# Split w_in weights saved to DRAM in the first token block and reloaded, already split, for the later blocks

A Trainium2 kernel in Tile, reviewed for correctness before it was run.

## The reference

~~~python
import jax, jax.numpy as jnp
from jax import lax
import numpy as np
D_MODEL = 1024
BATCH = 1
SEQ = 2048
DEPTH = 1
DEC_BATCH = 8
DEC_SEQ = 16
PAST_LEN = 1024
CHUNK = 64
D_MIX = D_MODEL
D_POOL = D_MIX // 4
D_GMLP = (D_MIX - D_POOL) // 2
D_CONV = D_MIX - D_POOL - D_GMLP
POOL_WINDOWS = (2, 4, 8, 16)
N_POOL_GROUPS = len(POOL_WINDOWS)
POOL_GROUP = D_POOL // N_POOL_GROUPS
POOL_CTX = max(POOL_WINDOWS) - 1
GMLP_CHUNK = 128
GMLP_HEADS = 4
GMLP_HEAD_DIM = D_GMLP // GMLP_HEADS
CONV_WIDTH = 31
CONV_CTX = CONV_WIDTH - 1
COL_SIZES = (D_POOL, D_POOL, D_GMLP, D_GMLP, D_GMLP, D_CONV, D_CONV, D_CONV)
D_IN = sum(COL_SIZES)
SPLITS = tuple(int(s) for s in np.cumsum(COL_SIZES)[:-1])
ALPHA = (2 * DEPTH) ** 0.25
BETA = (8 * DEPTH) ** -0.25
LN_EPS = 1e-5
kernel_name = 'hybrid_pool_gmlp_conformer_stream_step'
def layer_norm(x, g, b):
    xf = x.astype(jnp.float32)
    mu = jnp.mean(xf, axis=-1, keepdims=True)
    xc = xf - mu
    var = jnp.mean(xc * xc, axis=-1, keepdims=True)
    y = xc * lax.rsqrt(var + LN_EPS) * g.astype(jnp.float32) + b.astype(jnp.float32)
    return y.astype(x.dtype)
def pool_mixer(ext, a, pos0, pool_w, pool_scale):
    B, T, _ = a.shape
    cs = jnp.cumsum(ext.astype(jnp.float32), axis=1)
    cs = jnp.pad(cs, ((0, 0), (1, 0), (0, 0)))
    pos = pos0 + jnp.arange(T)
    af = a.astype(jnp.float32)
    diffs = []
    for g, w in enumerate(POOL_WINDOWS):
        sl = slice(g * POOL_GROUP, (g + 1) * POOL_GROUP)
        s = cs[:, POOL_CTX + 1:POOL_CTX + 1 + T, sl] - cs[:, POOL_CTX + 1 - w:POOL_CTX + 1 - w + T, sl]
        cnt = jnp.minimum(w, pos + 1).astype(jnp.float32)
        diffs.append(s / cnt[None, :, None] - af[..., sl])
    d = jnp.stack(diffs, axis=2)
    y = jnp.einsum('btgc,gce->btge', d, pool_w.astype(jnp.float32)).reshape(B, T, D_POOL)
    return (y * pool_scale.astype(jnp.float32)).astype(a.dtype)
def spatial_mix(v, w_s, b_s):
    B, T, _ = v.shape
    nc = -(-T // GMLP_CHUNK)
    pad = nc * GMLP_CHUNK - T
    vp = jnp.pad(v, ((0, 0), (0, pad), (0, 0))).reshape(B, nc, GMLP_CHUNK, GMLP_HEADS, GMLP_HEAD_DIM)
    mask = jnp.tril(jnp.ones((GMLP_CHUNK, GMLP_CHUNK), dtype=bool))
    wm = jnp.where(mask[None], w_s, jnp.zeros_like(w_s))
    z = jnp.einsum('hts,bnshc->bnthc', wm, vp) + jnp.transpose(b_s)[:, :, None]
    return z.reshape(B, nc * GMLP_CHUNK, D_GMLP)[:, :T]
def conformer_tail(ext, conv_w, conv_b, ln_g, ln_b, pw_w, pw_b):
    y = lax.conv_general_dilated(ext, conv_w[:, None, :].astype(ext.dtype), (1,), 'VALID',
                                 dimension_numbers=('NWC', 'WIO', 'NWC'),
                                 feature_group_count=D_CONV) + conv_b
    y = jax.nn.silu(layer_norm(y, ln_g, ln_b))
    return jnp.einsum('btc,ce->bte', y, pw_w) + pw_b
def mixer_layer(x, pool_left, conv_left, pos0, w_in, pool_w, pool_scale, gmlp_ln_g, gmlp_ln_b,
                gmlp_w, gmlp_b, conv_w, conv_b, conv_ln_g, conv_ln_b, conv_pw_w, conv_pw_b,
                w_out, b_out, ln_g, ln_b):
    h = jnp.einsum('btd,de->bte', x, w_in)
    a, g_a, u, v, g_b, c1, c2, g_c = jnp.split(h, SPLITS, axis=-1)
    pool_ext = jnp.concatenate([pool_left.astype(a.dtype), a], axis=1)
    y_a = pool_mixer(pool_ext, a, pos0, pool_w, pool_scale)
    v_n = layer_norm(v, gmlp_ln_g, gmlp_ln_b)
    y_b = u * spatial_mix(v_n, gmlp_w, gmlp_b)
    c = c1 * jax.nn.sigmoid(c2)
    conv_ext = jnp.concatenate([conv_left.astype(c.dtype), c], axis=1)
    y_c = conformer_tail(conv_ext, conv_w, conv_b, conv_ln_g, conv_ln_b, conv_pw_w, conv_pw_b)
    mixed = jnp.concatenate([jax.nn.silu(g_a) * y_a, jax.nn.silu(g_b) * y_b,
                             jax.nn.silu(g_c) * y_c], axis=-1)
    out = jnp.einsum('bte,ed->btd', mixed, w_out) + b_out
    x_new = layer_norm(ALPHA * x + out, ln_g, ln_b)
    return x_new, pool_ext[:, -POOL_CTX:], conv_ext[:, -CONV_CTX:], v_n
def setup_inputs(seed: int = 0) -> dict:
    key = jax.random.key(seed)
    ks = jax.random.split(key, 24)
    f32 = jnp.float32
    nrm = lambda k, s, sc: (jax.random.normal(k, s, f32) * sc)
    return {
        'x_prompt': nrm(ks[0], (BATCH, SEQ, D_MODEL), 1.0),
        'x_sample': nrm(ks[1], (DEC_BATCH, DEC_SEQ, D_MODEL), 1.0),
        'state_pool': nrm(ks[2], (DEPTH, DEC_BATCH, POOL_CTX, D_POOL), 1.0),
        'state_conv': nrm(ks[3], (DEPTH, DEC_BATCH, CONV_CTX, D_CONV), 0.5),
        'w_in': nrm(ks[4], (DEPTH, D_MODEL, D_IN), D_MODEL ** -0.5),
        'pool_w': nrm(ks[5], (DEPTH, N_POOL_GROUPS, POOL_GROUP, POOL_GROUP), POOL_GROUP ** -0.5),
        'pool_scale': 1.0 + nrm(ks[6], (DEPTH, D_POOL), 0.02),
        'gmlp_ln_g': 1.0 + nrm(ks[7], (DEPTH, D_GMLP), 0.02),
        'gmlp_ln_b': nrm(ks[8], (DEPTH, D_GMLP), 0.02),
        'gmlp_w': nrm(ks[9], (DEPTH, GMLP_HEADS, GMLP_CHUNK, GMLP_CHUNK), GMLP_CHUNK ** -0.5),
        'gmlp_b': 1.0 + nrm(ks[10], (DEPTH, GMLP_HEADS, GMLP_CHUNK), 0.02),
        'conv_w': nrm(ks[11], (DEPTH, CONV_WIDTH, D_CONV), CONV_WIDTH ** -0.5),
        'conv_b': nrm(ks[12], (DEPTH, D_CONV), 0.02),
        'conv_ln_g': 1.0 + nrm(ks[13], (DEPTH, D_CONV), 0.02),
        'conv_ln_b': nrm(ks[14], (DEPTH, D_CONV), 0.02),
        'conv_pw_w': nrm(ks[15], (DEPTH, D_CONV, D_CONV), D_CONV ** -0.5),
        'conv_pw_b': nrm(ks[16], (DEPTH, D_CONV), 0.02),
        'w_out': nrm(ks[17], (DEPTH, D_MIX, D_MODEL), BETA * D_MIX ** -0.5),
        'b_out': nrm(ks[18], (DEPTH, D_MODEL), 0.02),
        'ln_g': 1.0 + nrm(ks[19], (DEPTH, D_MODEL), 0.02),
        'ln_b': nrm(ks[20], (DEPTH, D_MODEL), 0.02),
    }
def reference(x_prompt, x_sample, state_pool, state_conv, w_in, pool_w, pool_scale, gmlp_ln_g,
              gmlp_ln_b, gmlp_w, gmlp_b, conv_w, conv_b, conv_ln_g, conv_ln_b, conv_pw_w,
              conv_pw_b, w_out, b_out, ln_g, ln_b):
    Bp = x_prompt.shape[0]
    hp, hs = x_prompt, x_sample
    pool_p, conv_p, pool_s, conv_s, v_s = [], [], [], [], []
    for l in range(DEPTH):
        params = (w_in[l], pool_w[l], pool_scale[l], gmlp_ln_g[l], gmlp_ln_b[l], gmlp_w[l], gmlp_b[l],
                  conv_w[l], conv_b[l], conv_ln_g[l], conv_ln_b[l], conv_pw_w[l], conv_pw_b[l],
                  w_out[l], b_out[l], ln_g[l], ln_b[l])
        zp = jnp.zeros((Bp, POOL_CTX, D_POOL), hp.dtype)
        zc = jnp.zeros((Bp, CONV_CTX, D_CONV), hp.dtype)
        hp, np_pool, np_conv, _ = mixer_layer(hp, zp, zc, 0, *params)
        pool_p.append(np_pool)
        conv_p.append(np_conv)
        hs, ns_pool, ns_conv, ns_v = mixer_layer(hs, state_pool[l], state_conv[l], PAST_LEN, *params)
        pool_s.append(ns_pool)
        conv_s.append(ns_conv)
        v_s.append(ns_v)
    new_pool_prompt = jnp.stack(pool_p)
    new_conv_prompt = jnp.stack(conv_p)
    new_pool_sample = jnp.stack(pool_s)
    new_conv_sample = jnp.stack(conv_s)
    new_gmlp_v_sample = jnp.stack(v_s)
    return (hp, hs, new_pool_prompt, new_conv_prompt, new_pool_sample, new_conv_sample, new_gmlp_v_sample)
_first_inputs = setup_inputs
def setup_inputs(seed=0):
    import zlib
    import numpy as np
    out = dict(_first_inputs(seed))
    spreads = {}
    factors = {'pool_scale': 8.0,
     'gmlp_ln_g': 2.816,
     'gmlp_ln_b': 2.975,
     'gmlp_b': 8.0,
     'conv_b': 8.0,
     'conv_ln_g': 8.0,
     'conv_ln_b': 8.0,
     'conv_pw_b': 8.0,
     'b_out': 3.542,
     'ln_g': 2.834,
     'ln_b': 2.949}
    for name, (base, spread) in spreads.items():
        noise = np.random.default_rng([zlib.crc32(name.encode()), seed]).standard_normal(out[name].shape)
        drawn = base * np.exp(spread * noise) if base else spread * noise
        out[name] = __import__('jax').numpy.asarray(drawn.astype(out[name].dtype))
    for name, factor in factors.items():
        out[name] = (out[name] * factor).astype(out[name].dtype)
    return out
_narrow_inputs = setup_inputs
def setup_inputs(seed=0):
    out = dict(_narrow_inputs(seed))
    wider = {'pool_scale': 6.86,
     'gmlp_ln_g': 3.17,
     'gmlp_ln_b': 3.17,
     'gmlp_b': 4.73,
     'conv_ln_g': 7.03,
     'conv_ln_b': 7.61,
     'conv_pw_b': 5.08,
     'ln_g': 3.18,
     'ln_b': 3.19}
    for name, times in wider.items():
        mean = out[name].mean()
        out[name] = (mean + times * (out[name] - mean)).astype(out[name].dtype)
    return out
_drawn_inputs = setup_inputs
def setup_inputs(seed=0):
    import zlib
    import numpy as np
    out = dict(_drawn_inputs(seed))
    spreads = {}
    factors = {}
    for name, (base, spread) in spreads.items():
        noise = np.random.default_rng([zlib.crc32(name.encode()), seed]).standard_normal(out[name].shape)
        drawn = base * np.exp(spread * noise) if base else spread * noise
        out[name] = __import__('jax').numpy.asarray(drawn.astype(out[name].dtype))
    for name, factor in factors.items():
        out[name] = (out[name] * factor).astype(out[name].dtype)
    return out
~~~

## The kernel before

This version passed the check below.

Parts that the change does not touch are left out, as marked.

~~~python
import heapq
from contextlib import ExitStack
import concourse.bass as bass
import concourse.tile as tile
from concourse import mybir
from concourse._compat import with_exitstack
from concourse.masks import make_identity
F32 = mybir.dt.float32
F32R = mybir.dt.float32r
AF = mybir.ActivationFunctionType
ALU = mybir.AluOpType
D = 1024
P = 128
KT = D // P
SEQ = 2048
NB, TS = 8, 16
NTILE = SEQ // P + 1
POOLC, CONVC = 15, 30
TAPS = 31
ALPHA = 2.0 ** 0.25
EPS = 1e-5
COL = {"a": 0, "ga": 256, "u": 512, "v": 896, "gb": 1280, "c1": 1664, "c2": 2048, "gc": 2432}
GROUPS = [
# ... lines 24 to 32 left out
BLOCKS = [list(range(0, 6)), list(range(6, 12)), list(range(12, 17))]
TMAX = 768
RING, STAGE = 6, 4
TAILQ = 9
START = 6.0
WARM = 8
STEP = 3.9
CST = {}
# ... lines 41 to 45 left out
NCST = _n
def splits(total):
# ... lines 48 to 50 left out
    for i in range(n):
        w = -(-(tiles - t) // (n - i))
        out.append((t * P, w * P))
        t += w
    return out
@with_exitstack
def encoder_kernel(ctx: ExitStack, tc: tile.TileContext, a):
    nc = tc.nc
    PS = bass.MemoryType.PSUM
    const = ctx.enter_context(tc.tile_pool(name="const", bufs=1))
    core = ctx.enter_context(tc.tile_pool(name="core", bufs=1))
    psm = ctx.enter_context(tc.tile_pool(name="psm", bufs=6, space=PS))
    pst = ctx.enter_context(tc.tile_pool(name="pst", bufs=2, space=PS))
    dram = ctx.enter_context(tc.tile_pool(name="dram", bufs=1, space=bass.MemoryType.DRAM))
    ctx.enter_context(tc.manual_schedule())
    class Clock:
        pe = START
        dve = 0.0
        seq = 0
    events, fill = [], []
    def after(us, fn):
        Clock.seq += 1
        heapq.heappush(events, (Clock.pe + us, Clock.seq, fn))
    def run_fill():
        while fill and Clock.dve < Clock.pe - 0:
            fill.pop(0)[1]()
    def drain(tag=None):
        while fill and (tag is None or any(t == tag for t, _ in fill)):
            fill.pop(0)[1]()
    def poll(us):
        Clock.pe += us
        while events and events[0][0] <= Clock.pe:
            heapq.heappop(events)[2]()
        run_fill()
    def flush():
        while events:
            heapq.heappop(events)[2]()
    class Vector:
        def __getattr__(self, name):
            fn = getattr(nc.vector, name)
            def call(*args, **kw):
                size = kw["in_"] if name.startswith("bn") else kw["out"] if "out" in kw else args[0]
                n = 1
                for d in size.shape[1:]:
                    n *= d
                over = 0.13 if name == "scalar_tensor_tensor" else 0.07
                Clock.dve += over + 1.05 * n / (1920 if name == "tensor_scalar" else 960)
                return fn(*args, **kw)
            return call
    vec = Vector()
    warm = const.tile([P, 1], F32, name="warm")
    nc.vector.memset(warm, 0.0)
    nc.scalar.activation(out=warm, in_=warm, func=AF.Silu)
    mhalf = const.tile([P, 1], F32, name="mhalf")
    nc.gpsimd.memset(mhalf, -0.5)
    onec = const.tile([P, 1], F32, name="onec")
    nc.gpsimd.memset(onec, 1.0)
    eps = const.tile([P, 1], F32, name="eps")
    nc.gpsimd.memset(eps, EPS)
    ring = {}
    def split(hi, lo, src, then=None):
        nc.scalar.copy(hi, src)
        def low():
            vec.tensor_tensor(out=lo, in0=src, in1=hi.bitcast(F32), op=ALU.subtract)
            if then is not None:
                then()
        if ring.get("ready"):
            after(1.0, low)
        else:
            low()
    def stage():
        return core.tile([P, TMAX], F32, tag="stage", bufs=STAGE, name="stage")
    class Piece:
        def __init__(self, key, src, cols):
            self.key, self.n, self.cols = key, src.shape[1], cols
            self.st = stage()[:, :self.n * cols].rearrange("p (k c) -> p k c", k=self.n)
            nc.sync.dma_start(out=self.st, in_=src)
        def split(self, then=None):
            hi = core.tile([P, 2, 384], F32R, tag="whi", bufs=RING, name="whi")
            lo = core.tile([P, 2, 384], F32R, tag="wlo", bufs=RING, name="wlo")
            split(hi[:, :self.n, :self.cols], lo[:, :self.n, :self.cols], self.st, then)
            ring.setdefault(self.key, []).append((hi, lo))
    def wslice(key, k, c0, n):
        hi, lo = ring[key][k // 2]
        return hi[:, k % 2, c0:c0 + n], lo[:, k % 2, c0:c0 + n]
    def mm3(outs, kdim=KT, hook=None):
        for k in range(kdim):
            for ps, lhs, rhs in outs:
                lh, ll = lhs(k)
                rh, rl = rhs(k)
                nc.tensor.matmul(ps, lh, rh, start=(k == 0), stop=False)
                nc.tensor.matmul(ps, lh, rl, start=False, stop=False)
                nc.tensor.matmul(ps, ll, rh, start=False, stop=(k == kdim - 1))
            if hook is not None:
                hook(k)
            poll(sum(3 * (o[0].shape[-1] / 2400 + 0.0025) for o in outs))
        Clock.dve = max(Clock.dve, Clock.pe)
    gofs = []
    o = 0
    for g in GROUPS:
        gofs.append(o)
        o += len(g) * P * KT
    def w_in(key, g):
        w = len(GROUPS[g]) * P
        v = a["w_in"][:, gofs[g]:gofs[g] + KT * w].rearrange("p (k c) -> p k c", k=KT)
        return [lambda k0=k0: Piece(key, v[:, k0:k0 + 2, :], w) for k0 in range(0, KT, 2)]
    xhi = [None] * (KT // 2)
    xlo = [None] * (KT // 2)
    class XRow:
        def __init__(self, b, k, mid=None):
            self.k, self.T = k, len(BLOCKS[b]) * P
            t0 = BLOCKS[b][0] * P
            self.st = stage()[:, :self.T]
            src = a["xT"][k * P:(k + 1) * P, t0:t0 + self.T]
            if mid is None:
                nc.sync.dma_start(out=self.st, in_=src)
            else:
                nc.sync.dma_start(out=self.st[:, :384], in_=src[:, :384])
                mid()
                nc.sync.dma_start(out=self.st[:, 384:], in_=src[:, 384:])
        def split(self, then=None, halves=False):
            kp, h = divmod(self.k, 2)
            if h == 0:
                xhi[kp] = core.tile([P, 2, TMAX], F32R, tag=f"xhi{kp}", name=f"xhi{kp}")
                xlo[kp] = core.tile([P, 2, TMAX], F32R, tag=f"xlo{kp}", name=f"xlo{kp}")
            for t in (slice(0, 384), slice(384, self.T)) if halves else (slice(0, self.T),):
                split(xhi[kp][:, h, t], xlo[kp][:, h, t], self.st[:, t], then)
    def xslice(k, t0, n):
        return xhi[k // 2][:, k % 2, t0:t0 + n], xlo[k // 2][:, k % 2, t0:t0 + n]
    wz = const.tile([P, 512], mybir.dt.bfloat16, name="wz")
    nc.gpsimd.memset(wz, 0.0)
    wps = pst.tile([P, 512], F32, tag="tr", name="wps")
    for _ in range(WARM):
        nc.tensor.matmul(wps, wz[:, 0:P], wz, start=True, stop=True)
    wg = w_in((0, 0), 0)
    wv = a["w_in"][:, 0:KT * 384].rearrange("p (k c) -> p k c", k=KT)
    w0 = stage().rearrange("p (k c) -> p k c", k=2)
    whi0 = core.tile([P, 2, 384], F32R, tag="whi", bufs=RING, name="whi")
    wlo0 = core.tile([P, 2, 384], F32R, tag="wlo", bufs=RING, name="wlo")
    ring[0, 0] = [(whi0, wlo0)]
    rows = []
    for k in range(2):
        rows.append(XRow(0, k, lambda k=k: nc.sync.dma_start(out=w0[:, k, :], in_=wv[:, k, :])))
    w1 = wg[1]()
    for k in range(2):
        nc.vector.tensor_copy(whi0[:, k, :], w0[:, k, :])
        nc.vector.tensor_tensor(out=wlo0[:, k, :], in0=w0[:, k, :], in1=whi0[:, k, :].bitcast(F32),
                                op=ALU.subtract)
        rows[k].split(halves=True)
    w1.split()
    for k in range(2, KT, 2):
        rows = [XRow(0, k), XRow(0, k + 1)]
        if k < 6:
            w1 = wg[k // 2 + 1]()
        for r in rows:
            r.split()
        if k < 6:
            w1.split()
    cst = const.tile([P, NCST], F32, name="cst")
    nc.sync.dma_start(out=cst, in_=a["cst"])
    def C(name, j=0, n=1):
        return cst[:, CST[name][0] + j:CST[name][0] + j + n]
    ident = const.tile([P, P], F32, name="ident")
    make_identity(nc, ident)
    ones = const.tile([P, P], F32R, name="ones")
    nc.scalar.activation(out=ones, in_=ident, func=AF.Identity, scale=0.0, bias=onec)
    onef = ones.bitcast(F32)
    cw = const.tile([P, 3 * TAPS], F32, name="cw")
    nc.vector.tensor_scalar_mul(cw, C("cw", 0, 3 * TAPS), 0.5)
    cp = ctx.enter_context(tc.tile_pool(name="convp", bufs=1))
    tmp_cm = tc.tile_pool(name="tmp", bufs=1, reuse_waits="tile")
    tmp = tmp_cm.__enter__()
    vg = tmp.tile([P, 384], F32, name="vg")
    vb = tmp.tile([P, 384], F32, name="vb")
    wss = tmp.tile([P, 4, P], F32, name="wss_c")
    wst = [tmp.tile([P, 4, P], F32R, name=f"wst{x}") for x in ("hi", "lo")]
    pw = [tmp.tile([P, 2, P], F32R, name=f"poolw{x}") for x in ("hi", "lo")]
    nc.gpsimd.memset(wss, 0.0)
    def load_v():
        nc.sync.dma_start(out=vg, in_=a["gmlp_ln_g"].partition_broadcast(P))
        nc.sync.dma_start(out=vb, in_=a["gmlp_ln_b"].partition_broadcast(P))
        w = raw("wst0", 4)
        nc.sync.dma_start(out=w, in_=a["gw"])
        after(10, lambda: keep_lower(w))
        after(14, lambda: split(*wst, w))
    def raw(name, n):
        return tmp.tile([P, TMAX // P, 384], F32, tag="wide", name=name).rearrange(
            "p a b -> p (a b)")[:, :n * P].rearrange("p (n t) -> p n t", t=P)
    def load_pool():
        w = raw("pw0", 2)
        nc.gpsimd.memset(w, 0.0)
        for j in range(2):
            for h in range(2):
                r = slice(h * 64, h * 64 + 64)
                nc.sync.dma_start(out=w[r, j, r], in_=a["pool_w"][2 * j + h])
        after(8, lambda: split(*pw, w))
    def load_small():
        for i in range(NB):
            r = slice(i * TS, (i + 1) * TS)
            nc.sync.dma_start(out=wss[r, :, r], in_=a["gw"][0:TS, :, 0:TS])
    def keep_lower(w):
        nc.gpsimd.affine_select(out=w, in_=w, compare_op=ALU.is_ge, fill=0.0, base=0,
                                pattern=[[0, 4], [1, P]], channel_multiplier=-1)
    after(12, load_pool)
    after(24, load_v)
    after(130, load_small)
    after(145, lambda: keep_lower(wss))
    mixd = [dram.tile([P, D], F32, name=f"mix{i}") for i in range(NTILE)]
    stored = {}
    def store(q, j, src):
        nc.sync.dma_start(out=mixd[q][:, j * P:j * P + src.shape[1]], in_=src)
        stored[q] = stored.get(q, 0) + src.shape[1]
    halo_a = const.tile([P, 2, POOLC], F32, name="halo_a")
    halo_c = const.tile([P, 3, CONVC], F32, name="halo_c")
    nc.gpsimd.memset(halo_a, 0.0)
    nc.gpsimd.memset(halo_c, 0.0)
    exts = cp.tile([P, 3, NB, CONVC + TS], F32, name="cexts")
    aexts = tmp.tile([P, 2, NB, POOLC + TS], F32, name="aexts")
    def load_states():
        for j in range(3):
            nc.sync.dma_start(out=exts[:, j, :, 0:CONVC], in_=a["state_conv"][j * P:(j + 1) * P])
        for j in range(2):
            nc.sync.dma_start(out=aexts[:, j, :, 0:POOLC], in_=a["state_pool"][j * P:(j + 1) * P])
    def double_states():
        nc.gpsimd.tensor_scalar(exts[:, :, :, 0:CONVC], exts[:, :, :, 0:CONVC], 2.0, 0.0,
# ... lines 276 to 278 left out
    def stats(src, npiece, nm, then):
        st = const.tile([P, npiece, 6], F32, tag=f"st{npiece}", bufs=4, name=nm + "st")
        for i in range(npiece):
            vec.bn_stats(out=st[:, i, :], in_=src(i))
        mv = const.tile([P, 2], F32, tag="mv", bufs=4, name=nm + "mv")
        vec.bn_aggr(out=mv, in_=st.rearrange("p a b -> p (a b)"))
# ... lines 285 to 288 left out
    def rstd(mv, nm):
        rs = const.tile([P, 1], F32, tag="rs", bufs=4, name=nm + "rs")
        nc.gpsimd.tensor_scalar(rs, mv[:, 1:2], 1.0, EPS, op0=ALU.mult, op1=ALU.add)
        nc.gpsimd.tensor_tensor(out=rs, in0=rs, in1=mhalf, op=ALU.pow)
        nm_ = const.tile([P, 1], F32, tag="nm", bufs=4, name=nm + "nm")
        nc.gpsimd.tensor_scalar(nm_, mv[:, 0:1], rs, -1.0, op0=ALU.mult, op1=ALU.mult)
        return rs, nm_
    def normalise(out, src, rs, nm_):
        nc.scalar.activation(out=out, in_=src, func=AF.Identity, scale=rs, bias=nm_)
    pwhi = const.tile([P, 3, 384], F32R, name="pwhi")
    pwlo = const.tile([P, 3, 384], F32R, name="pwlo")
    def load_pw():
        st = [stage()[:, :384] for _ in range(3)]
        for k in range(3):
            nc.sync.dma_start(out=st[k], in_=a["conv_pw_w"][k * P:(k + 1) * P, :])
        for k in range(3):
            split(pwhi[:, k, :], pwlo[:, k, :], st[k])
    conv_state = {}
    def prompt_width(b):
        return min(len(BLOCKS[b]), SEQ // P - BLOCKS[b][0]) * P
    def c_in(b, todo, wkey, hook=None):
        T, Tp = len(BLOCKS[b]) * P, prompt_width(b)
        runs, pss = [], {}
        for what, j, c0 in todo:
            if what == "c2":
                drain(j)
                ext = cp.tile([P, CONVC + TMAX], F32, tag=f"cext{j}", name=f"cext{j}")
                conv_state[(b, "ext", j)] = ext
                nc.gpsimd.tensor_copy(ext[:, 0:CONVC], halo_c[:, j, :])
            for t0, n in splits(T):
                ps = psm.tile([P, 512], F32, tag="mm", name="ps_c")
                pss[(what, j, t0)] = ps
                runs.append((ps[:, :n], lambda k, c0=c0: wslice(wkey, k, c0, P),
                             lambda k, t0=t0, n=n: xslice(k, t0, n)))
        if len(todo) > 1:
            mm3(runs)
        for what, j, c0 in todo:
            ext = conv_state[(b, "ext", j)]
            for t0, n in splits(T):
                if len(todo) == 1:
                    mm3([runs.pop(0)], hook=hook if t0 > 0 else None)
                ps = pss[(what, j, t0)]
                m = max(min(n, Tp - t0), 0)
                pieces = []
                if m > 0:
                    pieces.append((ext[:, CONVC + t0:CONVC + t0 + m], ps[:, :m]))
                if m < n:
                    pieces.append((exts[:, j, :, CONVC:], ps[:, m:n].rearrange("p (b t) -> p b t", b=NB)))
                for e, p in pieces:
                    if what == "c2":
# ... lines 339 to 342 left out
            if what == "c1":
                nc.gpsimd.tensor_copy(halo_c[:, j, :], ext[:, Tp:Tp + CONVC])
                if conv_state.get("held") is None:
                    conv(b, j)
                else:
                    conv_state["held"].append(lambda j=j: conv(b, j))
    def conv(b, j):
        T, Tp = len(BLOCKS[b]) * P, prompt_width(b)
        ext = conv_state[(b, "ext", j)]
        acc = cp.tile([P, TMAX], F32, tag=f"acc{j}", name=f"acc{j}")
        conv_state[(b, "acc", j)] = acc
        parts = [(acc[:, 0:Tp], lambda k: ext[:, k:k + Tp])]
        if T > Tp:
            parts.append((acc[:, Tp:T].rearrange("p (b t) -> p b t", b=NB),
                          lambda k: exts[:, j, :, k:k + TS]))
        def tap(k, out, src):
            w = cw[:, j * TAPS + k:j * TAPS + k + 1]
            if k == 0:
                vec.tensor_scalar(out, src(k), w, C("cb", j), op0=ALU.mult, op1=ALU.add)
            else:
                vec.scalar_tensor_tensor(out=out, in0=src(k), scalar=w, in1=out, op0=ALU.mult, op1=ALU.add)
        for k in range(TAPS):
            for out, src in parts:
                fill.append((j, lambda k=k, out=out, src=src: tap(k, out, src)))
        if T > Tp:
            def states():
                ns = cp.tile([P, 384], F32, tag="s", bufs=2, name="ncs")[:, :(1 + NB) * CONVC]
                ns = ns.rearrange("p (i t) -> p i t", t=CONVC)
                nc.scalar.mul(ns[:, 0, :], ext[:, Tp:Tp + CONVC], 0.5)
                nc.scalar.mul(ns[:, 1:, :], exts[:, j, :, TS:TS + CONVC], 0.5)
                nc.sync.dma_start(out=a["o_conv_p"][j * P:(j + 1) * P], in_=ns[:, 0, :])
                nc.sync.dma_start(out=a["o_conv_s"][j * P:(j + 1) * P], in_=ns[:, 1:, :])
            after(90, states)
    def c_gate(b, todo, wkey, hook=None):
        T = len(BLOCKS[b]) * P
        runs = []
        for j, c0 in todo:
            if j == 0:
                conv_state[(b, "sg")] = cp.tile([P, 3, TMAX], F32, tag="sgc", name="sgc")
            for t0, n in splits(T):
                ps = psm.tile([P, 512], F32, tag="mm", name="ps_gc")
                runs.append((ps[:, :n], lambda k, c0=c0: wslice(wkey, k, c0, P),
                             lambda k, t0=t0, n=n: xslice(k, t0, n)))
        if len(todo) > 1:
            mm3(runs, hook=hook)
        sg = conv_state[(b, "sg")]
        for j, c0 in todo:
            for t0, n in splits(T):
                r = runs.pop(0)
                if len(todo) == 1:
                    mm3([r], hook=hook if t0 > 0 else None)
                nc.scalar.activation(out=sg[:, j, t0:t0 + n], in_=r[0], func=AF.Silu)
    def tail_steps(b):
        st = {}
        def add3(x, y, name):
            s = cp.tile([P, 384], F32, tag="s", bufs=2, name=name)[:, :x.shape[1]]
# ... lines 399 to 401 left out
        def sums(i, t0, n):
            x = [conv_state[(b, "acc", j)][:, t0:t0 + n] for j in range(3)]
            x = add3(x[0], x[1:], "csum")
            hi = cp.tile([P, 384], F32R, tag=f"shi{i}", name="shi")[:, :n]
            lo = cp.tile([P, 384], F32R, tag=f"slo{i}", name="slo")[:, :n]
            split(hi, lo, x)
            st["sum", i] = (hi, lo)
        def centre(i, t0, n):
            ps = pst.tile([P, 384], F32, tag="tr", name="ps_mean")[:, :n]
            for x, first in zip(st["sum", i], (True, False)):
                nc.tensor.matmul(ps, ones, x, start=first, stop=not first)
            def go():
                sq = cp.tile([P, 3, 384], F32, tag="mixs", name="csq")
# ... lines 415 to 423 left out
        def variance(i, t0, n):
            ps = pst.tile([P, 384], F32, tag="tr", name="ps_var")
# ... lines 426 to 433 left out
            v = const.tile([P, 3], F32, tag="cvar", bufs=2, name="cvar")[:, :nt]
            rb = cp.tile([P, 384], F32, tag="s", bufs=2, name="crs").rearrange("p (i t) -> p i t", t=P)
# ... lines 436 to 444 left out
        def scale(i, t0, n):
            ps = pst.tile([P, 384], F32, tag="tr", name="ps_rstd")
# ... lines 447 to 452 left out
        def gate(t0, n, j):
            s = cp.tile([P, 384], F32, tag="s", bufs=2, name="s")
            hi = cp.tile([P, 384], F32R, tag=f"shi{j}", name="shi")
            lo = cp.tile([P, 384], F32R, tag=f"slo{j}", name="slo")
# ... lines 457 to 460 left out
        def pointwise(t0, n, j):
            nt = n // P
            if j == 0:
                st["m", t0] = cp.tile([P, 3, 3, P], F32, tag="mixs", bufs=1, name="mixs")
            m = st["m", t0]
            sg = conv_state[(b, "sg")]
            ps = psm.tile([P, 512], F32, tag="mm", name="ps_pw")
# ... lines 468 to 477 left out
        d = cp.tile([P, 3, TMAX], F32, tag="dc", name="dc")
# ... lines 479 to 504 left out
    def b_v(b, wkey, hook=None):
        tiles = BLOCKS[b]
        zb = tmp.tile([P, TMAX // P, 384], F32, tag="wide", name="zb")
        b_state[b] = zb
        i = 0
        while i < len(tiles):
            run = [q for q in tiles[i:i + 3] if q < NTILE - 1] or [tiles[i]]
            sample = run[0] == NTILE - 1
            if len(run) > 1:
                vn = tmp.tile([P, 3, 384], F32, tag="vn", bufs=2, name="vn")
            else:
                vn = tmp.tile([P, 384], F32, tag="yb", bufs=2, name="vn1").rearrange("p (r c) -> p r c", r=1)
            for r, q in enumerate(run):
                ps = psm.tile([P, 512], F32, tag="mm", name="ps_v")
# ... lines 519 to 530 left out
            def mix(h, i=i, n=len(run), vn=vn, sample=sample):
                c = slice(h * 96, (h + 1) * 96)
                if n == 3:
                    v = [tmp.tile([P, 384], F32R, tag=x, bufs=2, name=x)[:, :n * 96]
# ... lines 535 to 540 left out
                def product():
                    ps = psm.tile([P, 512], F32, tag="mm", name="ps_z")
# ... lines 543 to 552 left out
    def b_gate(b, wkey, hook=None):
        zb = b_state[b]
        for i in range(len(BLOCKS[b])):
            ps = psm.tile([P, 512], F32, tag="mm", name="ps_gb")
            mm3([(ps[:, :384], lambda k: xslice(k, i * P, P), lambda k: wslice(wkey, k, 0, 384))],
                hook=hook if i == len(BLOCKS[b]) - 1 else None)
            sg = tmp.tile([P, 384], F32, tag="sg", bufs=4, name="sgb")
# ... lines 560 to 562 left out
    def b_u(b, wkey, hook=None):
        zb = b_state[b]
        for i, q in enumerate(BLOCKS[b]):
            ps = psm.tile([P, 512], F32, tag="mm", name="ps_u")
            mm3([(ps[:, :384], lambda k: xslice(k, i * P, P), lambda k: wslice(wkey, k, 0, 384))],
                hook=hook if i == len(BLOCKS[b]) - 1 else None)
            def out(ps=ps, i=i, q=q):
                yb = tmp.tile([P, 384], F32, tag="yb", bufs=2, name="yb")
                vec.tensor_tensor(out=yb, in0=ps[:, :384], in1=zb[:, i, :], op=ALU.mult)
                def turn():
                    tp = pst.tile([P, 384], F32, tag="tr", name="tp_b")
                    for j in range(3):
                        nc.tensor.transpose(tp[:, j * P:(j + 1) * P], yb[:, j * P:(j + 1) * P], ident)
                    st = tmp.tile([P, 384], F32, tag="yt", bufs=2, name="yt")
# ... lines 577 to 584 left out
    def a_gate(b, j, wkey, c0, hook=None):
        T = len(BLOCKS[b]) * P
        sg = tmp.tile([P, TMAX], F32, tag="sga", bufs=2, name="sga")
        a_state[j] = sg
        for t0, n in splits(T):
            ps = psm.tile([P, 512], F32, tag="mm", name="ps_ga")
            mm3([(ps[:, :n], lambda k: wslice(wkey, k, c0, P), lambda k: xslice(k, t0, n))],
                hook=hook if t0 > 0 else None)
            nc.scalar.activation(out=sg[:, t0:t0 + n], in_=ps[:, :n], func=AF.Silu)
    def a_main(b, j, wkey, c0, hook=None):
        T, Tp = len(BLOCKS[b]) * P, prompt_width(b)
        ext = tmp.tile([P, 1152], F32, tag="vn", bufs=2, name="aext")[:, :POOLC + TMAX]
        nc.gpsimd.tensor_copy(ext[:, 0:POOLC], halo_a[:, j, :])
        for t0, n in splits(T):
            ps = psm.tile([P, 512], F32, tag="mm", name="ps_a")
            mm3([(ps[:, :n], lambda k: wslice(wkey, k, c0, P), lambda k: xslice(k, t0, n))],
                hook=hook if t0 > 0 else None)
            m = max(min(n, Tp - t0), 0)
            if m > 0:
# ... lines 604 to 607 left out
        d = tmp.tile([P, 1152], F32, tag="vn", bufs=2, name="dpool")
        def windows(x, s1, s2, out, L, first):
            cur, w, bufs_ = x, 1, [s1, s2]
            for step in range(1 if j == 0 else 3):
                lo = 2 * w - 1
                dst = bufs_[step % 2]
                vec.tensor_tensor(out=dst(lo, L), in0=cur(lo, L), in1=cur(lo - w, L - w), op=ALU.add)
                cur, w = dst, 2 * w
            dst = s2 if cur is s1 else s1
            vec.scalar_tensor_tensor(out=dst(POOLC, L), in0=cur(POOLC - w, L - w), scalar=C("mask", j),
                                           in1=cur(POOLC, L), op0=ALU.mult, op1=ALU.add)
# ... lines 619 to 623 left out
        wide = tmp.tile([P, TMAX // P, 384], F32, tag="wide", name="s12").rearrange("p a b -> p (a b)")
# ... lines 625 to 627 left out
        if T > Tp:
            r1, r2 = (tmp.tile([P, 384], F32, tag="sg", bufs=4, name=nm)[:, :NB * (POOLC + TS)]
# ... lines 630 to 632 left out
            def states():
                nc.sync.dma_start(out=a["o_pool_p"][j * P:(j + 1) * P], in_=ext[:, Tp:Tp + POOLC])
                nc.sync.dma_start(out=a["o_pool_s"][j * P:(j + 1) * P], in_=aexts[:, j, :, TS:TS + POOLC])
            after(4, states)
        sg = a_state[j]
        st = {}
        def halve(t0, n):
            st["d", t0] = [tmp.tile([P, 384], F32R, tag=x, bufs=2, name=x)[:, :n] for x in ("vhi", "vlo")]
            split(*st["d", t0], d[:, t0:t0 + n])
        def mix(t0, n):
            ps = psm.tile([P, 512], F32, tag="mm", name="ps_pool")
            hi, lo = st["d", t0]
            nc.tensor.matmul(ps[:, :n], pw[0][:, j, :], hi, start=True, stop=False)
            nc.tensor.matmul(ps[:, :n], pw[0][:, j, :], lo, start=False, stop=False)
            nc.tensor.matmul(ps[:, :n], pw[1][:, j, :], hi, start=False, stop=True)
            y = tmp.tile([P, 384], F32, tag="yt", bufs=2, name="ya")
            vec.scalar_tensor_tensor(out=y[:, :n], in0=ps[:, :n], scalar=C("psc", j),
                                           in1=sg[:, t0:t0 + n], op0=ALU.mult, op1=ALU.mult)
            for i in range(n // P):
                after(2, lambda i=i: store(BLOCKS[b][t0 // P + i], j, y[:, i * P:(i + 1) * P]))
        for i, (t0, n) in enumerate(splits(T)):
            after(7 + 2 * i, lambda t0=t0, n=n: halve(t0, n))
            after(13.5 + 2 * i, lambda t0=t0, n=n: mix(t0, n))
    class Loader:
        def __init__(self, jobs):
            self.jobs, self.out, self.used = list(jobs), [], 0
            self.start()
        def start(self):
            while self.jobs and self.used + self.jobs[0][1] <= STAGE:
                fn, w = self.jobs.pop(0)
                self.used += w
                self.out.append((fn(), w))
        def next(self, n=1):
            for _ in range(n):
                if self.out:
                    job, w = self.out.pop(0)
                    job.split(lambda w=w: self.free(w))
        def free(self, w):
            self.used -= w
            self.start()
        def hook(self, plan):
            return lambda k: self.next(plan.get(k, 0))
    LASTB, LASTG = len(BLOCKS) - 1, len(GROUPS) - 1
    def group_work(b, g, hook):
        key, group = (b, g), GROUPS[g]
        what = group[0][0]
        if what in ("v", "gb", "u"):
            {"v": b_v, "gb": b_gate, "u": b_u}[what](b, key, hook)
        elif what in ("c1", "c2"):
            todo = [(w, j, c * P) for c, (w, j) in enumerate(group)]
            if g == 0:
                c_in(b, todo[:2], key)
                todo = todo[2:]
            for i, t in enumerate(todo):
                c_in(b, [t], key, hook if i == len(todo) - 1 else None)
        elif g == LASTG:
            c_gate(b, [(0, 0)], key)
            c_gate(b, [(1, P), (2, 2 * P)], key, hook)
        else:
            for c, (what, j) in enumerate(group):
                {"ga": a_gate, "a": a_main}[what](b, j, key, c * P, hook if c == len(group) - 1 else None)
    ring["ready"] = True
    after(60, load_pw)
    for b in range(len(BLOCKS)):
        if b > 0:
            drain()
            conv_state["held"] = []
            spread(tail_steps(b - 1))
        for g in range(LASTG):
            loads = Loader([(fn, 1) for fn in w_in((b, g + 1), g + 1)])
            after(6, loads.next)
            after(9, loads.next)
            group_work(b, g, loads.hook({1: 1, 3: 1}))
        if b < LASTB:
            W = [(fn, 1) for fn in w_in((b + 1, 0), 0)]
            X = [(lambda k=k: XRow(b + 1, k), 1) for k in range(KT)]
            loads = Loader(W[:2] + X[:1] + W[2:3] + X[1:3] + W[3:] + X[3:])
            group_work(b, LASTG, loads.hook({1: 1, 2: 1, 3: 2, 4: 2, 5: 2, 6: 2}))
            loads.next(3)
            X = None
    flush()
    tmp_cm.__exit__(None, None, None)
    op = ctx.enter_context(tc.tile_pool(name="outp", bufs=1, reuse_waits="tile"))
    ahead = {}
    class Mixed:
        def __init__(self, q):
            assert stored[q] == D
            self.q = q
            self.st = [(c0, n, stage()[:, :n]) for c0, n in ((0, TMAX), (TMAX, D - TMAX))]
            for c0, n, st in self.st:
                nc.sync.dma_start(out=st, in_=mixd[q][:, c0:c0 + n])
        def split(self, then=None):
            mhi = op.tile([P, KT, P], F32R, tag="mhi", bufs=3, name="mhi")
            mlo = op.tile([P, KT, P], F32R, tag="mlo", bufs=3, name="mlo")
            for c0, n, st in self.st:
                split(mhi.rearrange("p k t -> p (k t)")[:, c0:c0 + n],
                      mlo.rearrange("p k t -> p (k t)")[:, c0:c0 + n], st, then if c0 > 0 else None)
            ahead[self.q] = (mhi, mlo)
    wv = a["w_out"].rearrange("(k p) c -> p k c", p=P)
    wo = []
    class WPart:
        def __init__(self, kp, part):
            self.kp, self.part = kp, part
            self.st, n = stage(), 0
            for h, c0, c1 in (((0, 0, TMAX),), ((0, TMAX, D), (1, 0, 512)), ((1, 512, D),))[part]:
                nc.sync.dma_start(out=self.st[:, n:n + c1 - c0], in_=wv[:, 2 * kp + h, c0:c1])
                n += c1 - c0
            self.n = n
        def split(self, then=None):
            kp, part, n = self.kp, self.part, self.n
            if part == 0:
                wo.append([core.tile([P, 2, TMAX], F32R, tag=f"{x}{kp}", name=f"wo{x}{kp}")
                           .rearrange("p k c -> p (k c)") for x in ("xhi", "xlo")])
            if part < 2:
                hi, lo = (w[:, part * TMAX:part * TMAX + n] for w in wo[kp])
            else:
                hi, lo = (core.tile([P, 2, 384], F32R, tag=x, bufs=RING, name=x)
                          .rearrange("p k c -> p (k c)")[:, :n] for x in ("whi", "wlo"))
                wo[kp] += [hi, lo]
            split(hi, lo, self.st[:, :n], then)
    jobs = [(lambda q=q: Mixed(q), 2) for q in range(3)]
    jobs += [(lambda kp=kp, part=part: WPart(kp, part), 1) for kp in range(KT // 2) for part in range(3)]
    loads = Loader(jobs)
    group_work(LASTB, LASTG, loads.hook({1: 2, 2: 1, 3: 2, 4: 1, 5: 2, 6: 1}))
    while loads.out:
        loads.next()
        flush()
    bc = {}
    for nm in ("b_out", "ln_g", "ln_b"):
        bc[nm] = op.tile([P, D], F32, name=nm)
        nc.sync.dma_start(out=bc[nm], in_=a[nm].partition_broadcast(P))
    nc.gpsimd.tensor_scalar(bc["b_out"], bc["b_out"], 1.0 / ALPHA, 0.0, op0=ALU.mult, op1=ALU.add)
    def wout(k, c0, n):
        kp, h = divmod(k, 2)
        if h == 0 or c0 < 512:
            o = h * D + c0
            return wo[kp][0][:, o:o + n], wo[kp][1][:, o:o + n]
        return wo[kp][2][:, c0 - 512:c0 - 512 + n], wo[kp][3][:, c0 - 512:c0 - 512 + n]
    def cols(q):
        return ((0, 512), (512, 512)) if q < NTILE - 1 else ((0, 512), (512, 256), (768, 256))
    resid = {}
    last = const.tile([P, KT, 6], F32, name="last")
    def load_resid(q):
        xr = op.tile([P, D], F32, tag="xr", bufs=5, name="xr")
        nc.sync.dma_start(out=xr, in_=a["x_prompt"][q * P:(q + 1) * P, :] if q < NTILE - 1 else a["x_sample"])
        resid[q] = xr
    def add_bias(q):
        nc.gpsimd.tensor_tensor(out=resid[q], in0=resid[q], in1=bc["b_out"], op=ALU.add)
    def out_runs(q):
        mhi, mlo = ahead.pop(q)
        runs = []
        for c0, n in cols(q):
            ps = psm.tile([P, 512], F32, tag="mm", name="ps_o")
            runs.append((ps[:, :n], lambda k: (mhi[:, k, :], mlo[:, k, :]), lambda k, c0=c0, n=n: wout(k, c0, n)))
        return runs
    def out_finish(q, runs, together):
        y = resid[q]
        for (c0, n), r in zip(cols(q), runs):
            if not together:
                mm3([r])
            vec.scalar_tensor_tensor(out=y[:, c0:c0 + n], in0=y[:, c0:c0 + n], scalar=ALPHA,
# ... lines 794 to 798 left out
        if q < NTILE - 1:
# ... lines 800 to 802 left out
            def gain():
                vec.tensor_tensor(out=y, in0=y, in1=bc["ln_g"], op=ALU.mult)
                vec.tensor_tensor(out=y, in0=y, in1=bc["ln_b"], op=ALU.add)
                after(2.5, lambda: nc.sync.dma_start(out=dst, in_=y))
            after(0.2, lambda: stats(lambda i: y[:, i * 512:(i + 1) * 512], 2, "o", norm))
        else:
            mv = const.tile([P, 2], F32, name="lmv")
# ... lines 810 to 819 left out
            for c in halves:
                vec.scalar_tensor_tensor(out=y[:, c], in0=y[:, c], scalar=rs, in1=bc["ln_b"][:, c],
                                         op0=ALU.mult, op1=ALU.add)
                nc.sync.dma_start(out=dst[:, c], in_=y[:, c])
            nc.sync.dma_start(out=dst[:, c2], in_=y[:, c2])
    for q in range(5):
        load_resid(q)
# ... lines 827 to 830 left out
    for q in range(2):
        out_finish(q, both[q], True)
    tail = tail_steps(LASTB)
    nxt = Mixed(3)
    for q in range(2, NTILE):
        if tail is not None and (not fill or q == TAILQ):
            drain()
            conv_state["held"] = []
            after(6, lambda tail=tail: spread(tail, 4.4))
            tail = None
        if q + 1 < NTILE:
            after(3, nxt.split)
            nxt = Mixed(q + 2) if q + 2 < NTILE else None
            after(3, lambda q=q: add_bias(q + 1))
# ... lines 845 to 848 left out
_OUTS = {
# ... lines 850 to 852 left out
def kernel(**inputs):
# ... lines 854 to 864 left out
    cst = np.zeros((P, NCST), f32)
    def put(name, arr):
        cst[:, CST[name][0]:CST[name][1]] = arr
    for name, key, n in (("cb", "conv_b", 3), ("clg", "conv_ln_g", 3), ("clb", "conv_ln_b", 3),
# ... lines 869 to 895 left out
    for k, v in arrays.items():
        aps[k[3:]] = nc.dram_tensor(k, v.shape, mybir.dt.from_np(v.dtype), kind="ExternalInput").ap()
    for k, s in _OUTS.items():
        aps[k] = nc.dram_tensor(k, s, F32, kind="ExternalOutput").ap()
# ... lines 900 to 912 left out
~~~

## The change

The first block of tokens still loads each `w_in` piece, splits it into float32r high and low parts, and now also writes both parts to a DRAM tile with `put`. Later blocks load the parts straight back with `Kept`, so ScalarE and VectorE no longer repeat the split. Odd groups place their first two k-pairs in the four `stage` buffers and the other two in the ring, while even groups take four ring slots. A whole group can therefore be prefetched while the previous one runs. The last group of the last block keeps the old path, and the loads of the next block's x rows are rescheduled around the new buffer use.

~~~diff
--- before.py
+++ after.py
@@ -120,17 +120,31 @@
             low()
     def stage():
         return core.tile([P, TMAX], F32, tag="stage", bufs=STAGE, name="stage")
     class Piece:
-        def __init__(self, key, src, cols):
-            self.key, self.n, self.cols = key, src.shape[1], cols
+        def __init__(self, key, src, cols, keep=None):
+            self.key, self.n, self.cols, self.keep = key, src.shape[1], cols, keep
             self.st = stage()[:, :self.n * cols].rearrange("p (k c) -> p k c", k=self.n)
             nc.sync.dma_start(out=self.st, in_=src)
         def split(self, then=None):
             hi = core.tile([P, 2, 384], F32R, tag="whi", bufs=RING, name="whi")
             lo = core.tile([P, 2, 384], F32R, tag="wlo", bufs=RING, name="wlo")
             split(hi[:, :self.n, :self.cols], lo[:, :self.n, :self.cols], self.st, then)
             ring.setdefault(self.key, []).append((hi, lo))
+            if self.keep is not None:
+                after(3, lambda: put(self.keep, hi, lo, self.cols))
+    def put(keep, hi, lo, cols):
+        for x, part in enumerate((hi, lo)):
+            nc.sync.dma_start(out=keep[:, x], in_=part[:, :, :cols].bitcast(F32))
+    class Kept:
+        def __init__(self, key, keep, cols, staged):
+            if staged:
+                parts = [stage().bitcast(F32R).rearrange("p (k c) -> p k c", k=2) for _ in range(2)]
+            else:
+                parts = [core.tile([P, 2, 384], F32R, tag=x, bufs=RING, name=x) for x in ("whi", "wlo")]
+            for x, part in enumerate(parts):
+                nc.sync.dma_start(out=part[:, :, :cols].bitcast(F32), in_=keep[:, x])
+            ring.setdefault(key, []).append(tuple(parts))
     def wslice(key, k, c0, n):
         hi, lo = ring[key][k // 2]
         return hi[:, k % 2, c0:c0 + n], lo[:, k % 2, c0:c0 + n]
     def mm3(outs, kdim=KT, hook=None):
@@ -152,9 +166,19 @@
         o += len(g) * P * KT
     def w_in(key, g):
         w = len(GROUPS[g]) * P
         v = a["w_in"][:, gofs[g]:gofs[g] + KT * w].rearrange("p (k c) -> p k c", k=KT)
-        return [lambda k0=k0: Piece(key, v[:, k0:k0 + 2, :], w) for k0 in range(0, KT, 2)]
+        if key[0] == 0:
+            kept[g] = [dram.tile([P, 2, 2, w], F32, name=f"keep{g}_{k0}") for k0 in range(0, KT, 2)]
+        keep = kept[g] if key[0] == 0 else [None] * (KT // 2)
+        return [lambda k0=k0: Piece(key, v[:, k0:k0 + 2, :], w, keep[k0 // 2]) for k0 in range(0, KT, 2)]
+    kept = {}
+    def w_kept(b, g):
+        w = len(GROUPS[g]) * P
+        return [lambda k=k: Kept((b, g), kept[g][k], w, g % 2 == 1 and k < 2) for k in range(KT // 2)]
+    def put_first():
+        hi, lo = ring[0, 0][0]
+        put(kept[0][0], hi, lo, 384)
     xhi = [None] * (KT // 2)
     xlo = [None] * (KT // 2)
     class XRow:
         def __init__(self, b, k, mid=None):
@@ -250,8 +274,9 @@
             nc.sync.dma_start(out=wss[r, :, r], in_=a["gw"][0:TS, :, 0:TS])
     def keep_lower(w):
         nc.gpsimd.affine_select(out=w, in_=w, compare_op=ALU.is_ge, fill=0.0, base=0,
                                 pattern=[[0, 4], [1, P]], channel_multiplier=-1)
+    after(5, put_first)
     after(12, load_pool)
     after(24, load_v)
     after(130, load_small)
     after(145, lambda: keep_lower(wss))
@@ -698,19 +723,47 @@
             drain()
             conv_state["held"] = []
             spread(tail_steps(b - 1))
         for g in range(LASTG):
-            loads = Loader([(fn, 1) for fn in w_in((b, g + 1), g + 1)])
-            after(6, loads.next)
-            after(9, loads.next)
-            group_work(b, g, loads.hook({1: 1, 3: 1}))
-        if b < LASTB:
-            W = [(fn, 1) for fn in w_in((b + 1, 0), 0)]
-            X = [(lambda k=k: XRow(b + 1, k), 1) for k in range(KT)]
-            loads = Loader(W[:2] + X[:1] + W[2:3] + X[1:3] + W[3:] + X[3:])
-            group_work(b, LASTG, loads.hook({1: 1, 2: 1, 3: 2, 4: 2, 5: 2, 6: 2}))
+            if b == 0 or (b, g + 1) == (LASTB, LASTG):
+                loads = Loader([(fn, 1) for fn in w_in((b, g + 1), g + 1)])
+                after(6, loads.next)
+                after(9, loads.next)
+                group_work(b, g, loads.hook({1: 1, 3: 1}))
+            else:
+                for i, fn in enumerate(w_kept(b, g + 1)):
+                    after(10 + i if g % 2 == 0 and i < 2 else 5 + i, fn)
+                group_work(b, g, None)
+        if b == 0:
+            W = w_kept(b + 1, 0)
+            after(5, W[0])
+            after(6, W[1])
+            loads = Loader([(lambda k=k: XRow(b + 1, k), 1) for k in range(KT)])
+            def leave(k):
+                if k in (2, 4):
+                    W[1 + k // 2]()
+                if 2 <= k < 7:
+                    loads.next()
+            group_work(b, LASTG, leave)
             loads.next(3)
-            X = None
+        elif b < LASTB:
+            for i, fn in enumerate(w_kept(b + 1, 0)):
+                after(5 + i, fn)
+            rows = {}
+            def load(*ks, b=b):
+                for k in ks:
+                    rows[k] = XRow(b + 1, k)
+            def leave(k):
+                if k in (2, 4):
+                    load(k - 2, k - 1)
+                if k == 5:
+                    for i in range(2):
+                        rows[i].split(lambda i=i: load(i + 4))
+            group_work(b, LASTG, leave)
+            for i in range(2, 4):
+                rows[i].split(lambda i=i: load(i + 4))
+            for i in range(4, KT):
+                after((2.5, 3.5, 5.5, 6.5)[i - 4], lambda i=i: rows[i].split())
     flush()
     tmp_cm.__exit__(None, None, None)
     op = ctx.enter_context(tc.tile_pool(name="outp", bufs=1, reuse_waits="tile"))
     ahead = {}
~~~

## The check

The check is the build for the chip, then a run in the instruction-level simulator with its race detector on. The run must end, and the outputs must be finite and agree with the reference within bounds. The ways it can end:

A. it passes
B. a data race: two accesses to the same memory (SBUF, PSUM or DRAM) that nothing orders, a PSUM bank conflict among them
C. a semaphore race: a wait that different increments can meet, or an increment or clear that is not ordered with a wait and can change what the wait sees
D. deadlock or hang: instructions wait on each other for ever, whether the build finds the cycle, the simulator stops, or the run times out
E. NaN or inf turns up in an output or on the way
F. wrong values: finite, but they differ from the reference by more than the check allows
G. a read of memory that was never written or still holds another tile's data, or an access out of bounds
H. the build refuses the kernel: no space, an operand or instruction that the hardware rules do not allow, or a check of the builder such as low-precision accumulation
I. the chip stops the program with an error

## The review, before the run

**Least trusted: the order in which `Kept` pieces enter `ring`.** `Kept.__init__` ends with `ring.setdefault(key, []).append(tuple(parts))`. `wslice` reads `ring[key][k // 2]`, so the call order must be pair 0, 1, 2, 3. The calls come from `after(10 + i if g % 2 == 0 and i < 2 else 5 + i, fn)`.

- For odd g the delays are 5, 6, 7, 8, which keeps the order.
- For even g they are 10, 11, 7, 8. All four share one `Clock.pe`, and `poll` and `flush` pop by time.
- The constructors therefore run as pairs 2, 3, 0, 1, and the list is `[pair2, pair3, pair0, pair1]`.

The matmul for k=0,1 then multiplies x rows 0–255 by weight rows 512–767, and the other pairs are swapped likewise. Shapes, dtypes and widths all agree, so nothing objects. This affects groups 1, 3, 5 and 7 of block 1, and groups 1, 3 and 5 of block 2. Prompt tokens from 768 on and all sample tokens get projections from mismatched rows, with errors the size of the values themselves. No later line sorts the list.

**Side effect on `stage`.** In block 1 group 7 the staged tiles sit at list positions 2 and 3, so they are read at k=4..7. `leave` issues `load(0, 1)` at k=2 and `load(2, 3)` at k=4, expecting them free. Those DMAs must wait for later matmuls. PE does not appear to need anything queued behind them on SP. SP should therefore only stall. If the builder needs slots free strictly in written order, this becomes a slot deadlock.

**Ring slots (RING=6).** Block 0 uses pieces 0–31.
- W[0] and W[1] (32, 33) reuse 26 and 27 from the finished group 6.
- W[2] at k=2 reuses 28 (k 0,1), and W[3] at k=4 reuses 29 (k 2,3). Both are safe.
- Afterwards even groups take four and odd groups two, so each load reuses slots of a finished group.
- The last group's pieces at hooks 1 and 3 reuse pairs 0 and 1 after their last matmul.

**Saves to DRAM.** `put` runs 3 µs after the split, and `low` 1 µs after it, so both parts are written first. Slot reuse is six pieces later. `put_first` covers pair 0 of group 0, and `wg[1]`..`wg[3]` carry `keep[1]`..`keep[3]`. Every `keep` tile is fully written, including the 256-wide groups. DRAM tiles have distinct names and are tracked like `mixd`, so the read-back is ordered.

**X rows.** For block 0 to 1, `leave` splits rows 0–4 at k=2..6 and `loads.next(3)` finishes rows 5–7. Each `xhi` pair is replaced after its last read. For block 1 to 2, rows 4 and 5 have both parts written by about 6.5 µs, when k=4 is emitted. Rows 6 and 7 are written before k=6.

**Dtypes.** The Trainium skill (DMA: Bandwidth & Descriptors) says a float32r destination counts as a cast, which only the GpSimd queue can do. Both sides are F32 (the SBUF side by `bitcast`), so the copy is plain and keeps the bits. A verifier that wants every float32r operand's writer to round could refuse it. The old code only wrote such tiles through ScalarE or VectorE, so this is not closed.

**Races, NaN.** Tile generates the waits for all new transfers, the staged tiles are fully written over `:cols`, and nothing new divides.

Chances: A 4%, B 2%, C 1%, D 10%, E 1%, F 65%, G 3%, H 13%, I 1%.

Forecast: F

## The result

The version gave wrong values.

~~~text
output 0 (1, 2048, 1024): relative error 8.852e-01 (under 2e-2 is asked for); farthest at (0, 1818, 77): 8.042673110961914 for -7.3093061447143555
output 1 (8, 16, 1024): relative error 1.003e+00 (under 2e-2 is asked for); farthest at (0, 0, 105): -10.016586303710938 for 4.220582962036133
output 2 (1, 1, 15, 256): relative error 9.883e-01 (under 2e-2 is asked for); farthest at (0, 0, 11, 233): 2.8079988956451416 for -2.7633445262908936
output 3 (1, 1, 30, 384): relative error 1.170e+00 (under 2e-2 is asked for); farthest at (0, 0, 8, 159): 1.6978840827941895 for -2.3824145793914795
output 4 (1, 8, 15, 256): relative error 1.007e+00 (under 2e-2 is asked for); farthest at (0, 5, 7, 156): -2.9354069232940674 for 2.7592215538024902
output 5 (1, 8, 30, 384): relative error 8.645e-01 (under 2e-2 is asked for); farthest at (0, 4, 14, 288): -2.0722999572753906 for 2.0872013568878174
output 6 (1, 8, 16, 384): relative error 4.445e-07 (under 2e-2 is asked for); farthest at (0, 0, 3, 230): -4.496496200561523 for -4.496506214141846
~~~

## The repair

A later version passed the same check. Against the failing version:

~~~diff
--- before.py
+++ after.py
@@ -130,26 +130,26 @@
             lo = core.tile([P, 2, 384], F32R, tag="wlo", bufs=RING, name="wlo")
             split(hi[:, :self.n, :self.cols], lo[:, :self.n, :self.cols], self.st, then)
             ring.setdefault(self.key, []).append((hi, lo))
             if self.keep is not None:
                 after(3, lambda: put(self.keep, hi, lo, self.cols))
     def put(keep, hi, lo, cols):
         for x, part in enumerate((hi, lo)):
             nc.sync.dma_start(out=keep[:, x], in_=part[:, :, :cols].bitcast(F32))
     class Kept:
-        def __init__(self, key, keep, cols, staged):
+        def __init__(self, key, k, keep, cols, staged):
             if staged:
                 parts = [stage().bitcast(F32R).rearrange("p (k c) -> p k c", k=2) for _ in range(2)]
             else:
                 parts = [core.tile([P, 2, 384], F32R, tag=x, bufs=RING, name=x) for x in ("whi", "wlo")]
             for x, part in enumerate(parts):
                 nc.sync.dma_start(out=part[:, :, :cols].bitcast(F32), in_=keep[:, x])
-            ring.setdefault(key, []).append(tuple(parts))
+            ring.setdefault(key, [None] * (KT // 2))[k] = tuple(parts)
     def wslice(key, k, c0, n):
         hi, lo = ring[key][k // 2]
         return hi[:, k % 2, c0:c0 + n], lo[:, k % 2, c0:c0 + n]
     def mm3(outs, kdim=KT, hook=None):
         for k in range(kdim):
             for ps, lhs, rhs in outs:
                 lh, ll = lhs(k)
                 rh, rl = rhs(k)
                 nc.tensor.matmul(ps, lh, rh, start=(k == 0), stop=False)
@@ -168,19 +168,19 @@
         w = len(GROUPS[g]) * P
         v = a["w_in"][:, gofs[g]:gofs[g] + KT * w].rearrange("p (k c) -> p k c", k=KT)
         if key[0] == 0:
             kept[g] = [dram.tile([P, 2, 2, w], F32, name=f"keep{g}_{k0}") for k0 in range(0, KT, 2)]
         keep = kept[g] if key[0] == 0 else [None] * (KT // 2)
         return [lambda k0=k0: Piece(key, v[:, k0:k0 + 2, :], w, keep[k0 // 2]) for k0 in range(0, KT, 2)]
     kept = {}
     def w_kept(b, g):
         w = len(GROUPS[g]) * P
-        return [lambda k=k: Kept((b, g), kept[g][k], w, g % 2 == 1 and k < 2) for k in range(KT // 2)]
+        return [lambda k=k: Kept((b, g), k, kept[g][k], w, g % 2 == 1 and k < 2) for k in range(KT // 2)]
     def put_first():
         hi, lo = ring[0, 0][0]
         put(kept[0][0], hi, lo, 384)
     xhi = [None] * (KT // 2)
     xlo = [None] * (KT // 2)
     class XRow:
         def __init__(self, b, k, mid=None):
             self.k, self.T = k, len(BLOCKS[b]) * P
             t0 = BLOCKS[b][0] * P
~~~

## Which parts matter

Each of these was run through the same check:

- only the part of the repair at lines 146 to 146 (from `ring.setdefault(key, []).append(tuple(parts))`) of the failing version: was refused by the build ("IndexError: list assignment index out of range /   line 160, in mm3: poll(sum(3 * (o[0].shape[-1] / 2400 + 0.0025) for o in outs)) /   line 83, in poll: heapq.heappop(events)[2]()")
- the repair without its part at lines 146 to 146 (from `ring.setdefault(key, []).append(tuple(parts))`) of the failing version: gave wrong values, as before

## Why

**The lines that cause it.** `Kept.__init__` files its tiles by order of call: `ring.setdefault(key, []).append(tuple(parts))`. `wslice` reads them by number: `hi, lo = ring[key][k // 2]`. The two agree only if the constructors run in the order pair 0, 1, 2, 3.

The calls are events: `after(10 + i if g % 2 == 0 and i < 2 else 5 + i, fn)`. Nothing moves `Clock.pe` between the four `after` calls, and `poll` and `flush` pop the heap by time.

- Odd `g`: delays 5, 6, 7, 8. The pairs arrive in order.
- Even `g`: delays 10, 11, 7, 8. Pairs 2 and 3 run first, then 0 and 1.

For even `g`, the list of group `g + 1` is therefore `[pair2, pair3, pair0, pair1]`. In `mm3`, step `k` multiplies x rows of k-tile `k` by weight rows of k-tile `(k + 4) mod 8`. The list has four entries of the right shape and dtype, and every tile is filled over `:cols`. So no index fails, nothing unwritten is read, and the result is a finite but wrong sum.

**How this fits the message.** Only the odd groups that come through this branch in blocks 1 and 2 are affected. Block 0 uses `Piece`, and its loader splits in order. Group 0 of blocks 1 and 2 is also loaded in order.

Outputs 2 to 5 hold late prompt rows and sample rows, all of which belong to block 2; output 5 also keeps 14 rows of each old convolution state. Their relative errors, from 0.86 to 1.17, are of the size of the values themselves, which fits sums over mismatched weight rows in part of the channels. Outputs 0 and 1 inherit the error.

Output 6 is right to 4.445e-07. It is the sample's normalised `v`, computed in block 2 from weights that also come through `Kept`. `c_in` takes group 0 and `c_gate` the last group, so a correct `v` places it in an even group, whose delays are in order. The group table itself is left out above. This output also shows that the save, the reload and the sample's columns of the new x rows work for this group, which takes the unstaged path.

**The repair.** `Kept` takes a pair number `k` and stores with `ring.setdefault(key, [None] * (KT // 2))[k] = tuple(parts)`. The slot no longer depends on when the event fires, so this cures the fault. The delays stay as they were.

The runs of parts show that the pieces belong together.

- Without the store line, values were wrong as before: a `k` that is passed but not used changes nothing.
- With the store line alone, the build stopped with "IndexError: list assignment index out of range". Without the parameter, `k` resolves to the enclosing function's variable. By the lines shown, `for k in range(2, KT, 2):` leaves it at 6, and index 6 is outside a list of four.

So the store is the cure, and the new parameter and the lambda that passes it are what it needs. No part of the repair is unrelated.

Making the delays increase for every `g` should also restore the order (not run); whether its slots and timing would work is not settled.

## On a chip

Yes, a chip should give the same wrong projections, because the order of the list is fixed in Python at build time and the emitted matmuls name the wrong weight slices. This rests on the code alone; no chip run is shown.

## The review in hindsight

The review was right about both the letter and the cause. The deciding step was to set the delays `10, 11, 7, 8` beside `append` and the index `k // 2`, then write out the list `[pair2, pair3, pair0, pair1]`. It also saw that all shapes and dtypes agree, so nothing would object, which led to F rather than an error.

The worries it left open came out safe in this run. The build accepted the DMA into float32r tiles through `bitcast(F32)`, and the program ran to its end although the staged tiles sat at list positions 2 and 3.

The sentence "all sample tokens get projections from mismatched rows" is to be read with the list of odd groups before it: the sample's `v` output, from another group, matched to 4.445e-07.

## What to carry to other kernels

When loads are issued by timed events and filed by `append`, while a reader indexes the list by number, write out the firing order for every branch of the delay expression. Equal shapes can hide a permutation: here it built and ran with finite values. Store by key instead, and pass the key explicitly, since a name borrowed from an enclosing scope can hold a stale loop value, as the IndexError here shows. An output that stays correct helps to find which branch is at fault.
